# A change to a kernel

A Trainium2 kernel in Tile. Each change is traced through the code before it is run; then its result is given, and at the end why.

## The inputs

From the reference program:

~~~python
D_MODEL = 1024
BATCH = 1
SEQ = 256
DEPTH = 1
CTX_LEN = 256
GRID_W = 64
EPS = 1e-6
N_MOD = 6
GDN_HEADS = 8
GDN_HEAD_DIM = 128
GDN_WIDTH = GDN_HEADS * GDN_HEAD_DIM
GDN_CHUNK = 64
CONV_SIZE = 3
GLA_HEADS = 4
GLA_KEY_DIM = D_MODEL // 2
GLA_VALUE_DIM = D_MODEL
GLA_DK = GLA_KEY_DIM // GLA_HEADS
GLA_DV = GLA_VALUE_DIM // GLA_HEADS
GLA_GATE_RANK = 16
GLA_GATE_NORMALIZER = 16.0
GLA_CHUNK = 64
N_EXPERTS = 32
TOP_K = 4
D_EXPERT = D_MODEL
SWIGLU_LIMIT = 7.0
SWIGLU_ALPHA = 1.702
MOE_BLOCK = 128
IN_SPLITS = (GDN_WIDTH, GDN_WIDTH, GDN_WIDTH, GDN_WIDTH, 2 * GDN_HEADS, 2 * GDN_HEADS,
             GLA_KEY_DIM, GLA_KEY_DIM, GLA_VALUE_DIM, GLA_VALUE_DIM, 2 * GLA_GATE_RANK, 2 * D_MODEL)
D_IN = 4 * GDN_WIDTH + 4 * GDN_HEADS + 2 * GLA_KEY_DIM + 2 * GLA_VALUE_DIM + 2 * GLA_GATE_RANK + 2 * D_MODEL
F32 = jnp.float32
_first_inputs = first_inputs
_narrow_inputs = first_inputs
D_MIX = D_MODEL
N_HEADS_A = 8
HEAD_DIM_A = 64
Q_BLOCK = 128
N_HEADS_B = 8
def setup_inputs(seed=0):
    out = dict(first_inputs(seed))
    for name, value in second_inputs(seed + 1).items():
        if name != "x":
            out[name + "_2"] = value
    return out
def setup_inputs(seed=0):
    import zlib
    import numpy as np
    out = dict(_drawn_inputs(seed))
    spreads = {}
    factors = {'q_lat_norm_2': 4.714, 'conv_b_2': 6.953}
    for name, (base, spread) in spreads.items():
        noise = np.random.default_rng([zlib.crc32(name.encode()), seed]).standard_normal(out[name].shape)
        drawn = base * np.exp(spread * noise) if base else spread * noise
        out[name] = __import__('jax').numpy.asarray(drawn.astype(out[name].dtype))
    for name, factor in factors.items():
        out[name] = (out[name] * factor).astype(out[name].dtype)
    return out
~~~

## The kernel

This version passes the check below. Parts that the changes do not touch are left out, as marked.

~~~python
import itertools
from contextlib import ExitStack, nullcontext
import concourse.bass as bass
import concourse.tile as tile
from concourse import mybir
F32 = mybir.dt.float32
F32R = mybir.dt.float32r
I32 = mybir.dt.int32
U32 = mybir.dt.uint32
AF = mybir.ActivationFunctionType
OP = mybir.AluOpType
PSUM = bass.MemoryType.PSUM
DRAM = bass.MemoryType.DRAM
P = 128
# ... lines 15 to 20 left out
    K = Ctx()
    K.tc, K.nc, K.I, K.es = tc, tc.nc, I, es
    nc = K.nc
    K.const = es.enter_context(tc.tile_pool(name="const", reuse_waits="tile", bufs=1))
    K.dram = es.enter_context(tc.tile_pool(name="scratch", bufs=1, space=DRAM))
    c = K.const
    jp = c.tile([P, P], F32, name="jp")
    nc.gpsimd.iota(jp, pattern=[[1, P]], base=0, channel_multiplier=-1, allow_small_or_imprecise_dtypes=True)
    K.ident = c.tile([P, P], F32, name="ident")
    nc.vector.tensor_scalar(K.ident, jp, 0.0, None, op0=OP.is_equal)
    K.upT = c.tile([P, P], F32, name="upT")
    nc.vector.tensor_scalar(K.upT, jp, 0.0, None, op0=OP.is_ge)
    K.loT = c.tile([P, P], F32, name="loT")
    nc.vector.tensor_scalar(K.loT, jp, 0.0, None, op0=OP.is_le)
    K.ones = c.tile([P, P], F32, name="ones")
    nc.vector.memset(K.ones, 1.0)
    return K
def split(K, src, hi, lo, lo_eng=None):
    K.nc.scalar.activation(hi, src, AF.Copy)
    (lo_eng or K.nc.vector).tensor_sub(lo, src, hi)
# ... lines 41 to 54 left out
    for _ in range(3):
# ... lines 56 to 75 left out
def pre(K, dbg=None):
# ... lines 77 to 79 left out
    K.psum_es = ExitStack()
    psum = K.psum_es.enter_context(tc.tile_pool(name="psum", reuse_waits="tile", bufs=1, space=PSUM))
    K.psum = psum
# ... lines 83 to 94 left out
    K.nmg = vecs[:, 16:24]
    K.gateb = vecs[:, 24:32]
    K.outg = c.tile([P, 3], F32, name="outg")
# ... lines 98 to 106 left out
    K.wsp = es.enter_context(tc.tile_pool(name="wsp", reuse_waits="tile", bufs=1))
# ... lines 108 to 115 left out
    K.csP = csP
    K.modT = c.tile([P, 2, 2, 8], F32, name="modT")
    K.modD = K.dram.tile([2, 2048], F32, name="modD")
# ... lines 119 to 149 left out
    K.h_es = ExitStack()
# ... lines 151 to 153 left out
    K.hh, K.hl = hh, hl
# ... lines 155 to 170 left out
    K.sc1 = c.tile([P, 2, 8], F32, name="sc1")
# ... lines 172 to 181 left out
    K.ring = ring
    K.early = early
    K.early_es = pe
    K.pre_es = es
    K.G = G
    K.mod_steps = mod_steps
def bcast_rows(nc, eng, out, src, n, parts=P):
    eng.dma_start(out, dap(src, 0, [[0, parts], [1, n]]))
def gates(K, dbg=None):
    tc, nc, I, c, psum = K.tc, K.nc, K.I, K.pc, K.psum
    K.pads = []
    K.gdn_es = ExitStack()
# ... lines 194 to 200 left out
    K.npad = 0
    es = ExitStack()
    gp = es.enter_context(tc.tile_pool(name="gp", reuse_waits="tile", bufs=1, side="right"))
    K.taps = c.tile([P, 216], F32, name="taps")
# ... lines 205 to 220 left out
    K.gr = c.tile([64, 512], F32, name="gr")
# ... lines 222 to 227 left out
    K.beta = c.tile([P, 2, 4, 8], F32, name="beta")
# ... lines 229 to 263 left out
    pg = K.G()
    nc.tensor.matmul(pg[:, 0:32], K.upT, gs[:, 0], start=True, stop=False, skip_group_check=True)
    nc.tensor.matmul(pg[:, 32:64], K.loT, gs[:, 1], start=False, stop=True, skip_group_check=True)
    K.gc = c.tile([P, 64], F32, name="gc")
    nc.vector.tensor_copy(K.gc, pg[:, 0:64])
    K.ngc = c.tile([P, 64], F32, name="ngc")
# ... lines 270 to 274 left out
    K.gD = K.dram.tile([64, P], F32, name="gD")
    nc.sync.dma_start(K.gD, grow)
    sel = gp.tile([P, 2, P], F32, name="sel")
    nc.vector.tensor_copy(sel[:, 0, :], K.ident[:, 127:128].to_broadcast([P, P]))
    nc.vector.tensor_copy(sel[:, 1, :], K.ident[:, 0:1].to_broadcast([P, P]))
    pl = K.G()
    nc.tensor.matmul(pl[:, 0:32], sel[:, 0, :], K.gc[:, 0:32], start=True, stop=False, skip_group_check=True)
    nc.tensor.matmul(pl[:, 32:64], sel[:, 1, :], K.gc[:, 32:64], start=False, stop=True, skip_group_check=True)
    K.gl = c.tile([P, 64], F32, name="gl")
    nc.scalar.activation(K.gl, pl[:, 0:64], AF.Exp)
    K.kds = c.tile([P, 64], F32, name="kds")
    nc.vector.tensor_sub(K.kds, pl[:, 0:64], K.gc)
    nc.scalar.activation(K.kds, K.kds, AF.Exp)
    K.neg = c.tile([P, 64], F32, name="neg")
    nc.scalar.activation(K.neg, K.gc, AF.Exp)
    nc.vector.tensor_scalar(K.neg, K.neg, -1.0, None, op0=OP.mult)
    K.isd = c.tile([P, 2], F32, name="isd")
    for d in range(2):
        nc.vector.tensor_reduce(K.isd[:, d:d + 1],
                                K.ident.rearrange("p (h d x) -> p d h x", d=2, x=16)[:, d],
                                axis=mybir.AxisListType.XY, op=OP.add)
    es.close()
    K.gpool = K.gdn_es.enter_context(tc.tile_pool(name="gdn", reuse_waits="tile", bufs=1, side="right"))
    K.oaD = K.dram.tile([P, 8, 2, P], F32, name="oaD")
    K.aq = c.tile([P, 2, 8], F32, name="aq")
    K.ABt = K.gpool.tile([P, 2, 2, 2, 4, P], F32, name="AB")
    K.AB = [K.ABt[:, x] for x in range(2)]
    nc.gpsimd.memset(K.ABt, 0.0)
def conv_silu(K, src, n_tok, ct, out, eng):
    nc = K.nc
    pl, pc = K.pads[K.npad % 2]
# ... lines 306 to 323 left out
def wsplit(K, src, n, eng=None):
# ... lines 325 to 329 left out
def gdn_pair(K, pr):
# ... lines 331 to 343 left out
    for hh in range(2):
# ... lines 345 to 369 left out
        for t in range(2):
            nc.tensor.matmul(pn[:, t:t + 1], sq[:, t * P:(t + 1) * P], K.ones[:, 0:1], start=(t == 0), stop=(t == 1),
                             skip_group_check=True)
# ... lines 373 to 394 left out
    for hh, H in enumerate(heads):
        h = H.h
        pg = K.G()
# ... lines 398 to 428 left out
    X = gp.tile([P, 2, 512], F32, name="X", bufs=1)
# ... lines 430 to 446 left out
    nc.scalar.activation(X[:, 1].rearrange("p (b a) -> p b a", a=32), Y.rearrange("p a b -> p b a"), AF.Copy)
    for c in range(2):
        cs = slice(c * 64, c * 64 + 64)
        SQ.dma_start(solD[0, cs], X[cs, 0])
        SQ.dma_start(dap(solD, P * 512 + c * 512, [[1024, 64], [1, 512]]), X[cs, 1])
# ... lines 452 to 458 left out
    for hh, H in enumerate(heads):
        H.T = [K.AB[d][:, hh, d] for d in range(2)]
        H.U = [K.AB[1 - d][:, hh, d] for d in range(2)]
    yield
def gdn_levels(K, heads):
    nc, gp = K.nc, K.gpool
    mt, A = heads[0].mt2, K.AB
    def T(d, p, c, n):
        return A[d][p:p + n, :, d, :, c:c + n]
    def U(d, p, c, n):
        return A[1 - d][p:p + n, :, d, :, c:c + n]
    def bank():
        return K.psum.tile([P, 2, 4, 64], F32, name="sc", bufs=2)
    pairs = [(0, 0, 32), (0, 64, 96), (1, 32, 0), (1, 96, 64)]
    px = bank()
    for d, s, r in pairs:
        for h in range(2):
            for t in range(4):
                nc.tensor.matmul(px[r:r + 32, h, t, 0:32], mt[s:s + 32, h, d, t, r:r + 32], T(d, s, s, 32)[:, h, t],
                                 start=True, stop=True, skip_group_check=True)
# ... lines 479 to 482 left out
    for d, s, r in pairs:
        for h in range(2):
            for t in range(4):
                u = U(d, r, r, 32)[:, h, t]
                nc.tensor.matmul(pz[r:r + 32, h, t, 0:32], u, x[r:r + 32, h, t], start=True, stop=True, skip_group_check=True)
                nc.tensor.matmul(pw[s:s + 32, h, t, 0:32], x[r:r + 32, h, t], u, start=True, stop=True, skip_group_check=True)
    for d, s, r in pairs:
        nc.scalar.activation(A[d][r:r + 32, :, d, :, s:s + 32], pz[r:r + 32, :, :, 0:32], AF.Copy, scale=-1.0)
        nc.scalar.activation(A[1 - d][s:s + 32, :, d, :, r:r + 32], pw[s:s + 32, :, :, 0:32], AF.Copy, scale=-1.0)
    for d, s, r in ((0, 0, 64), (1, 64, 0)):
        px = bank()
        for h in range(2):
            for t in range(4):
                nc.tensor.matmul(px[r:r + 64, h, t], mt[s:s + 64, h, d, t, r:r + 64], T(d, s, s, 64)[:, h, t],
                                 start=True, stop=True, skip_group_check=True)
# ... lines 498 to 500 left out
        for h in range(2):
            for t in range(4):
                nc.tensor.matmul(pz[s:s + 64, h, t], x[r:r + 64, h, t], U(d, r, r, 64)[:, h, t],
                                 start=True, stop=True, skip_group_check=True)
        nc.scalar.activation(A[1 - d][s:s + 64, :, d, :, r:r + 64], pz[s:s + 64], AF.Copy, scale=-1.0)
def gdn_scan(K, heads):
# ... lines 507 to 511 left out
    S = [None] * 4
    for i in range(4):
# ... lines 514 to 517 left out
        else:
            pk = bank()
            for c, ((H, d), t) in enumerate(zip(chains, ts)):
                nc.tensor.matmul(pk[:, c, :], H.kT[:, t * P:(t + 1) * P], S[c], start=True, stop=True, skip_group_check=True)
            ws = []
            for c, ((H, d), t) in enumerate(zip(chains, ts)):
# ... lines 524 to 528 left out
        for c, ((H, d), t) in enumerate(zip(chains, ts)):
            nc.tensor.matmul(pv[:, c, :], H.U[d][:, t, :], ws[c], start=True, stop=True, skip_group_check=True)
        if i < 3:
            pS = bank()
            vks = []
            for c, ((H, d), t) in enumerate(zip(chains, ts)):
# ... lines 535 to 537 left out
        if i >= 2:
            vns = []
            for c, ((H, d), t) in enumerate(zip(chains, ts)):
# ... lines 541 to 543 left out
        if i < 3:
            for c, ((H, d), t) in enumerate(zip(chains, ts)):
                nc.tensor.matmul(pS[:, c, :], H.kt[:, t, :], vks[c], start=True, stop=True, skip_group_check=True)
        if i >= 2:
            for c, ((H, d), t) in enumerate(zip(chains, ts)):
                o = po[:, c // 2, t, :]
                nc.tensor.matmul(o, H.qg[:, d, t, :], S[c], start=(i == 2 and c == 0), stop=False, skip_group_check=True)
                nc.tensor.matmul(o, H.at[:, d, t, :], vns[c], start=False, stop=(i == 3 and c == 3), skip_group_check=True)
        if i < 3:
            for c in range(4):
                sn = gp.tile([P, P], F32, name="S", bufs=6)
                if i == 0:
                    nc.scalar.activation(sn, pS[:, c, :], AF.Copy)
                else:
                    nc.vector.scalar_tensor_tensor(sn, S[c], K.gl[:, cols[c]:cols[c] + 1], pS[:, c, :], op0=OP.mult, op1=OP.add)
                S[c] = sn
# ... lines 560 to 563 left out
def gdn(K, dbg=None):
    K.glaD = K.dram.tile([P, 4, 2816], F32, name="glaD")
    K.actD = K.dram.tile([P, 4, 2, 1024], F32, name="actD")
    K.mp = K.gpool
# ... lines 568 to 588 left out
def lat_act(K, i, cg):
    nc = K.nc
    th = K.wsp.tile([P, 2, 256], F32, name="la", bufs=2)
    st = K.wsp.tile([P, 2, 256], F32, name="la", bufs=2) if i < 2 else th
# ... lines 593 to 598 left out
def gla_proj(K, h, to=None):
    nc, psum = K.nc, K.psum
    D = K.glaD[:, h]
    def out(ps, n, c0):
# ... lines 603 to 607 left out
        t = K.wsp.tile([P, 512], F32, name="la", bufs=2)
# ... lines 609 to 617 left out
def gla_gates(K, b):
    nc, gp, I = K.nc, K.gpool, K.I
    if b == 0:
        K.wga = []
        for d, s in enumerate("fb"):
# ... lines 623 to 640 left out
    for i, l in enumerate(ls):
# ... lines 642 to 656 left out
def tok_proj(K, col, tiles, done):
# ... lines 658 to 664 left out
    pss = [K.psum.tile([P, 512], F32, name="pj", bufs=2) for _ in range(len(tiles) // 2)]
    for k4 in range(2):
        hi = K.wsp.tile([P, 4, 256], F32R, name="whi", bufs=2)
        lo = K.wsp.tile([P, 4, 256], F32R, name="wlo", bufs=2)
        split(K, ws[k4], hi, lo)
        for t in tiles:
            o = pss[t // 2][:, t % 2 * 256:t % 2 * 256 + 256]
            ts = slice(t * P, (t + 1) * P)
            for kk in range(4):
# ... lines 674 to 676 left out
                mm3(nc, o, K.hh[:, k, ts], K.hl[:, k, ts], hi[:, kk, :], lo[:, kk, :], first, last, skip_group_check=True)
    for t in tiles:
        done(t, pss[t // 2][:, t % 2 * 256:t % 2 * 256 + 256])
def gla(K, dbg=None):
# ... lines 681 to 688 left out
    K.ob = K.mo.tile([P, 2, 4, 256], F32, name="ob", tag="x1")
# ... lines 690 to 703 left out
    for h in range(4):
# ... lines 705 to 711 left out
        for d in range(2):
# ... lines 713 to 718 left out
            nc.vector.tensor_sub(x, g[:, 0:2], g[:, 0:2, :, ri:ri + 1].to_broadcast([P, 2, 2, 64]))
# ... lines 720 to 726 left out
            B = g[:, 0:2, bi[0], bi[1]:bi[1] + 1].to_broadcast([P, 2, 64])
# ... lines 728 to 737 left out
            nc.vector.tensor_sub(kd.rearrange("p t s i -> p t (s i)"), last.to_broadcast([P, 4, P]),
# ... lines 739 to 749 left out
            S = None
            for i in range(4):
                t = CH[d][i]
                if i >= 2:
                    pa = K.G()
                    for sb in range(2):
                        nc.tensor.matmul(pa[sb * 64:sb * 64 + 64, sb * 64:sb * 64 + 64], k1[:, t, sb, :], q1[:, t, sb, :],
                                         start=True, stop=True, skip_group_check=True)
                    nc.tensor.matmul(pa[s0 * 64:s0 * 64 + 64, s1 * 64:s1 * 64 + 64], xx[:, 1, t, :], xx[:, 0, t, :],
                                     start=False, stop=True, skip_group_check=True)
# ... lines 760 to 763 left out
                    nc.gpsimd.affine_select(out=a, in_=a, pattern=[[st, P]], compare_op=OP.is_ge, fill=0.0, base=0,
                                            channel_multiplier=-st)
                    o = po[:, t * 256:(t + 1) * 256]
                    nc.tensor.matmul(o, qg[:, t].rearrange("p s i -> p (s i)"), S, start=(d == 0 and i == 2), stop=False,
                                     skip_group_check=True)
                    nc.tensor.matmul(o, a, v[:, t, :], start=False, stop=(d == 1 and i == 3), skip_group_check=True)
                if i < 3:
                    pS = psum.tile([P, 512], F32, name="sc", bufs=2)
                    nc.tensor.matmul(pS[:, :256], kdt[:, i, :], v[:, t, :], start=True, stop=True)
                    sn = gp.tile([P, 256], F32, name="S", bufs=6)
                    if i == 0:
                        nc.scalar.activation(sn, pS[:, :256], AF.Copy)
                    else:
                        nc.vector.scalar_tensor_tensor(sn, S, gl[:, t:t + 1], pS[:, :256], op0=OP.mult, op1=OP.add)
                    S = sn
# ... lines 779 to 793 left out
def norm_a(K):
# ... lines 795 to 797 left out
    K.na = []
# ... lines 799 to 804 left out
    for t in range(2):
        for h4 in range(2):
            junk = K.wsp.tile([P, 512], F32, name="la", bufs=2)
# ... lines 808 to 816 left out
def merge(K, rc, dbg=None):
    tc, nc, I, psum, c = K.tc, K.nc, K.I, K.psum, K.const
    es = ExitStack()
    mp = es.enter_context(tc.tile_pool(name="merge", reuse_waits="tile", bufs=1, side="right"))
    K.mp = mp
    gt = mp.tile([P, 2, 1024], F32, name="gt")
    xl = mp.tile([P, 2, 1024], F32, name="xl")
    g1 = mp.tile([P, 1024], F32, name="g1")
    feats = [[mp.tile([P, 8, 256], F32R, name="yT0" + n) for n in "hl"]]
    y = mp.tile([P, 2, 1024], F32, name="y")
    feats.append([mp.tile([P, 8, 256], F32R, name="yT1" + n) for n in "hl"])
    K.wload = []
    wpools = iter(K.rings[:2] + [K.ring] * 3 + K.rings[2:7] + [K.ring] * 2)
    def out_proj(name, lhs_hi, lhs_lo, order, done):
        pss = {}
        for n, k4 in order:
            if n not in pss:
                pss[n] = [psum.tile([P, 512], F32, name=("pj", "sc")[n], bufs=2) for _ in range(2)]
            wpool = next(wpools)
            src = I[name][0, k4 * 512:(k4 + 1) * 512, n * 512:(n + 1) * 512].rearrange("(k p) n -> p k n", p=P)
            with tc.issue_after(K.wload[-1]) if K.wload else nullcontext():
                if wpool is K.ring:
                    ws = [wpool.tile([P, 2, 512], F32, name="w") for _ in range(2)]
# ... lines 840 to 847 left out
            for k2 in range(2):
                hi = K.wsp.tile([P, 2, 512], F32R, name="whi", bufs=2)
                lo = K.wsp.tile([P, 2, 512], F32R, name="wlo", bufs=2)
                split(K, ws[k2], hi, lo)
# ... lines 852 to 864 left out
    def to_feat(src, scale, yTh, yTl):
        for k in range(8):
# ... lines 867 to 871 left out
            nc.vector.scalar_tensor_tensor(yTl[:, k, :], p[:, :256], sc, yTh[:, k, :], op0=OP.mult, op1=OP.subtract)
        return yTh, yTl
    for br in range(2):
        if br:
            gt = mp.tile([P, 2, 1024], F32, name="gt")
        nc.gpsimd.dma_start(gt, K.actD[:, 2 + br])
        if br == 0:
# ... lines 879 to 882 left out
        def done(t, n, ps):
            ns = slice(n * 512, (n + 1) * 512)
            if br == 0:
# ... lines 886 to 889 left out
        out_proj(("w_out_a", "w_out_b")[br], *yT, N_OUTER, done)
    route_consts(K, rc)
    half = rc.tile([P, 1], F32, name="half")
    nc.vector.memset(half, 0.5)
    yT = to_feat(lambda t, k: y[:, t, k * P:(k + 1) * P], lambda k: half,
                 *(mp.tile([P, 8, 256], F32R, name="yT0" + n) for n in "hl"))
    nc.gpsimd.dma_start(xl, I["x"].rearrange("o (t p) d -> p (o t) d", p=P))
    nc.gpsimd.dma_start(g1, dap(K.modD, 0, [[0, P], [1, 1024]]))
    gf = mp.tile([P, 2, 1024], F32, name="gf", tag="gt")
    nc.gpsimd.dma_start(gf[:, 0, :], dap(K.modD, 2048, [[0, P], [1, 1024]]))
    bcast_rows(nc, nc.gpsimd, gf[:, 1, :], I["norm_ffn_g"], 1024)
    K.x1 = K.mo.tile([P, 2, 1024], F32, name="x1")
    K.h2 = K.mo.tile([P, 2, 1024], F32, name="h2")
    K.g2 = K.mo.tile([P, 512], F32, name="g2")
    for dh in range(2):
        nc.gpsimd.dma_start(K.g2[dh * 64:dh * 64 + 64, :], dap(K.modD, 3072 + dh * 512, [[0, 64], [1, 512]]))
    G = gf[:, 0, :]
    nc.vector.scalar_tensor_tensor(G, G, 1.0, gf[:, 1, :], op0=OP.add, op1=OP.mult)
    ss = K.ss2 = rc.tile([P, 2, 2], F32, name="ss2")
    K.sh2 = K.mo.tile([P, 1024], F32, name="rows", bufs=2)
# ... lines 910 to 913 left out
        nc.vector.tensor_add(K.x1[:, t, ns], K.x1[:, t, ns], xl[:, t, ns])
        nc.vector.tensor_mul(K.h2[:, t, ns], K.x1[:, t, ns], G[:, ns])
        nc.scalar.activation(gf[:, 1, ns], K.x1[:, t, ns], AF.Square, accum_out=ss[:, t, n:n + 1])
    out_proj("w_out", *yT, K_OUTER, done)
    if dbg and "h2" in dbg:
        nc.sync.dma_start(dbg["h2"].rearrange("(t p) d -> p t d", p=P), K.h2)
        nc.sync.dma_start(dbg["x1"].rearrange("(t p) d -> p t d", p=P), K.x1)
# ... lines 921 to 926 stand in the diff
    nc, I = K.nc, K.I
    def bank():
        return K.psum.tile([P, 512], F32, name="mod", bufs=1)
    post_vecs(K, rc, bank)
    wr = rc.tile([P, 8, NE], F32, name="wr")
# ... lines 932 to 945 stand in the diff
    ih = K.ident.rearrange("p (i h e) -> p i e h", i=2, h=2)
    nc.vector.tensor_add(sel, ih[:, 0], ih[:, 1])
    pb = bank()
# ... lines 949 to 955 stand in the diff
        def T(name, *shape, dt=F32):
# ... lines 957 to 963 stand in the diff
        self.h2T = [mp.tile([P, 8, P], F32, name="xT", bufs=2) for _ in range(2)]
    def logits(self, t, n):
        nc, K = self.nc, self.K
        p = self.psum.tile([P, 512], F32, name="y", bufs=2)
        for kk in range(4):
            nc.tensor.transpose(p[:, kk * P:(kk + 1) * P], K.h2[:, t, (n * 4 + kk) * P:(n * 4 + kk + 1) * P], K.ident)
        nc.scalar.activation(self.h2T[t][:, n * 4:n * 4 + 4, :], p.rearrange("p (k n) -> p k n", k=4), AF.Copy)
        for k in range(n * 4, n * 4 + 4):
            nc.tensor.matmul(self.pl[:, t * NE:(t + 1) * NE], self.h2T[t][:, k, :], K.rc[0][:, k, :],
                             start=(t == 0 and k == 0), stop=(t == 1 and k == 7), skip_group_check=True)
    def scale(self, t):
        nc, ss = self.nc, self.K.ss2
        sq = self.rc.tile([P, 1], F32, name="sq2", bufs=2)
        nc.vector.tensor_add(sq, ss[:, t, 0:1], ss[:, t, 1:2])
        nc.vector.tensor_scalar(sq, sq, 1.0 / 1024, EPS, op0=OP.mult, op1=OP.add)
        rsqrt(self.K, self.rc, self.rs2[:, t:t + 1], sq, 1)
    def scaled(self, t, n):
        K, ns = self.K, slice(n * 512, (n + 1) * 512)
        return self.nc.vector.scalar_tensor_tensor(K.h2[:, t, ns], K.h2[:, t, ns], self.rs2[:, t:t + 1], K.sh2[:, ns],
                                                   op0=OP.mult, op1=OP.add)
    def top(self, t):
        K, nc, lg, A = self.K, self.nc, self.lg[:, t, :], self.A[:, t, :]
        _, br, _, _, iof, _, _ = K.rc
        nc.vector.scalar_tensor_tensor(lg, self.pl[:, t * NE:(t + 1) * NE], self.rs2[:, t:t + 1], br, op0=OP.mult, op1=OP.add)
# ... lines 988 to 996 stand in the diff
            self.nc.tensor.matmul(self.pc[:, o * NE:(o + 1) * NE], a, self.A[:, t, :], start=(t == 0 and o == 0),
                                  stop=(t == 1 and o == 2), skip_group_check=True)
    def slots(self):
        nc, pc, slot = self.nc, self.pc, self.slot
        nc.vector.scalar_tensor_tensor(slot, pc[:, :2 * NE].rearrange("p (t e) -> p t e", t=2), 1.0, self.A, op0=OP.add,
                                       op1=OP.mult)
        nc.vector.tensor_scalar(slot, slot, 1.0, None, op0=OP.subtract)
    def weights(self):
# ... lines 1005 to 1008 left out
        nc.vector.tensor_mul(Pw, lg, self.A)
        nc.vector.tensor_reduce(ps, Pw, axis=mybir.AxisListType.X, op=OP.add)
        nc.vector.reciprocal(ps, ps)
        nc.vector.tensor_mul(Pw, Pw, ps[:, :, None].to_broadcast([P, 2, NE]))
        nc.vector.tensor_copy(cnt[:, :NE], pc[:, 2 * NE:3 * NE])
        nc.vector.tensor_reduce(self.cmax, pc[:, 2 * NE:3 * NE], axis=mybir.AxisListType.X, op=OP.max)
        nc.vector.tensor_copy(cnt[:, NE:], self.cmax)
def moe(K, rc, dbg=None):
    tc, nc, I, c = K.tc, K.nc, K.I, K.const
    es = ExitStack()
    psum = es.enter_context(tc.tile_pool(name="psum3", reuse_waits="tile", bufs=1, space=PSUM))
    mp = es.enter_context(tc.tile_pool(name="moe", reuse_waits="tile", bufs=1))
    h2, x1 = K.h2, K.x1
    def tr():
        return psum.tile([P, 512], F32, name="tr", bufs=1)
# ... lines 1024 to 1031 stand in the diff
    def load_to(n, pinned=False):
        while nload[0] < min(n, len(chunks)):
            e, kind, k = chunks[nload[0]]
            w = K.rings[nload[0] % len(K.rings)].tile([P, 2048], F32, name="w")
            if kind == "gu":
                dma = nc.sync.dma_start(w, I["w_gu"][0, e, k * P:(k + 1) * P, :])
            else:
                dma = nc.sync.dma_start(w.rearrange("p (k n) -> p k n", k=2),
# ... lines 1040 to 1048 left out
    wr, br, bgu, bdn, iof, ups, sel = K.rc
    R = router(K, rc, psum, mp)
# ... lines 1051 to 1053 left out
    K.rows2 = post_row(K, "final_norm_g"), post_row(K, "norm_mix_pre_2")
# ... lines 1055 to 1058 left out
    def expert_act(pg, pl):
        a = mp.tile([P, 512], F32, name="ga")
        nc.vector.tensor_scalar(a, pg, 7.0, None, op0=OP.min)
        th = mp.tile([P, 512], F32, name="th")
        nc.scalar.activation(th, a, AF.Tanh, scale=0.851)
        b = mp.tile([P, 512], F32, name="gb")
        nc.vector.tensor_scalar(b, pl, -7.0, 7.0, op0=OP.max, op1=OP.min)
        nc.vector.scalar_tensor_tensor(b, b, 1.0, a, op0=OP.add, op1=OP.mult)
        nc.vector.scalar_tensor_tensor(b, th, 1.0, b, op0=OP.add, op1=OP.mult)
        return b
    def act_T(b):
# ... lines 1070 to 1072 left out
        aT = mp.tile([P, 4, P], F32, name="aT", tag="th")
        nc.scalar.activation(aT, p.rearrange("p (f n) -> p f n", f=4), AF.Copy, scale=0.5)
        return aT
    xTs, PwT, outs = {}, {}, {}
    def gather(g):
        S = mp.tile([P, 2, 2, CAP], F32, name="S", bufs=2)
        SP = mp.tile([P, 2, 2, CAP], F32, name="SP", bufs=1)
        xT = mp.tile([P, 8, 2, CAP], F32, name="xT", bufs=2)
        xTs[g] = xT
# ... lines 1082 to 1088 stand in the diff
                R.scaled(1, 1)
            for k4 in range(2):
                p = tr() if g else psum.tile([P, 512], F32, name="y", bufs=2)
                for kk in range(4):
                    for t in range(2):
                        k = k4 * 4 + kk
                        nc.tensor.matmul(p[:, kk * P:kk * P + m * CAP], h2[:, t, k * P:(k + 1) * P],
                                         S[:, t, e0:e1].rearrange("p e c -> p (e c)"), start=(kk == 0 and t == 0),
                                         stop=(kk == 3 and t == 1), skip_group_check=True)
                nc.scalar.activation(xT[:, k4 * 4:k4 * 4 + 4, e0:e1],
                                     p.rearrange("p (k e c) -> p k e c", k=4, e=2)[:, :, :m], AF.Copy)
            if e0 == 0:
                yield
        w = mp.tile([P, 2, P], F32, name="PwT", bufs=3)
        PwT[g] = w
        for t in range(2):
            nc.vector.tensor_mul(SP[:, t], S[:, t], Pw[:, t, g * 2:g * 2 + 2, None].to_broadcast([P, 2, CAP]))
        p = tr()
        for t in range(2):
            nc.tensor.transpose(p[:, t * P:(t + 1) * P], SP[:, t].rearrange("p e c -> p (e c)"), K.ident)
        nc.scalar.activation(w, p[:, :2 * P].rearrange("p (t n) -> p t n", t=2), AF.Copy)
# ... lines 1110 to 1126 stand in the diff
                for half in range(2):
# ... lines 1128 to 1135 stand in the diff
            load_to(nload[0] + 1)
            for kk in range(2):
                k = k2 * 2 + kk
                for dh in range(2):
                    nc.tensor.matmul(po[dh * CAP:(dh + 1) * CAP, :], aT[:, k % 4, (k // 4) * CAP:(k // 4 + 1) * CAP],
                                     w[:, kk * 1024 + dh * 512:kk * 1024 + dh * 512 + 512],
                                     start=(k == 0), stop=(k == 7), skip_group_check=True)
        if e % 2 == 0:
            outs[e // 2] = mp.tile([P, 1024], F32, name="o", bufs=2)
        for dh in range(2):
            hs = slice(dh * CAP, (dh + 1) * CAP)
            nc.vector.tensor_mul(outs[e // 2][e % 2 * CAP:(e % 2 + 1) * CAP, dh * 512:(dh + 1) * 512], po[hs], K.g2[hs])
    def combine(es_):
        if es_[0] == 0:
            p = tr()
            P2 = mp.tile([P, 2, 4, NE], F32, name="P2", tag="S", bufs=2)
            nc.vector.tensor_copy(P2, Pw[:, :, None, :].to_broadcast([P, 2, 4, NE]))
            for t in range(2):
                nc.tensor.transpose(p[:, t * P:(t + 1) * P], P2[:, t].rearrange("p q e -> p (q e)"), K.ident)
            PT = mp.tile([P, 2, P], F32, name="PT", tag="S", bufs=2)
            nc.scalar.activation(PT, p[:, :256].rearrange("p (t n) -> p t n", t=2), AF.Copy)
            for q in range(2):
                hs = slice(q * 64, q * 64 + NE)
                tc.keep_in_program_order(nc.vector.tensor_mul(bdn[hs, :], bdn[hs, :], K.g2[hs, :]))
        for t in range(2):
            ps = [psum.tile([P, 512], F32, name="y", bufs=2) for _ in range(2)]
            if es_[0] == 0:
                for dh in range(2):
                    hs = slice(dh * 64, dh * 64 + NE)
                    nc.tensor.matmul(ps[dh], PT[hs, t, :], bdn[hs, :], start=True, stop=False)
            g, hs = es_[0] // 2, slice(es_[0] % 2 * CAP, (es_[-1] % 2 + 1) * CAP)
# ... lines 1167 to 1170 left out
    accs = {0: biases(0)}
# ... lines 1172 to 1174 left out
    R.scale(1)
    R.top(1)
    R.count()
    tc.keep_in_program_order(R.scaled(1, 0))
    R.slots()
    g0 = gather(0)
    next(g0)
    R.weights()
    for e in range(NE):
        expert(e)
        if e == 0:
            for _ in g0:
                pass
        if e == 30:
            K.ahead = {}
            for spec in ((0, 4, 1536, 512), (4, 4, 1536, 512), (0, 8, 2048, 160), (0, 8, 0, 256)):
                post_load(K, "w_in_2", *spec, ahead=True)
            over(K, mp, psum, tr, expert_act, act_T, cnt, slot, Pw, iof, add_y)
        if e == 2:
            tc.keep_in_program_order(nc.vector.tensor_mul(K.rows2[1], K.rows2[1], K.rows2[0]))
        for es_ in COMBINE.get(e, ()):
            combine(es_)
        if e % 2 == 0 and e + 2 < NE:
            for _ in gather(e // 2 + 1):
                pass
    es.close()
def over(K, mp, psum, tr, expert_act, act_T, cnt, slot, Pw, iof, add_y):
    tc, nc, I = K.tc, K.nc, K.I
    m = nc.values_load(cnt[0:1, NE:NE + 1], min_val=0, max_val=256)
    op = ExitStack()
    with tc.If(m > CAP):
        with tc.tile_pool(name="over", reuse_waits="tile", bufs=1) as vp:
            with tc.For_i(0, NE) as e:
                n = nc.values_load(cnt[0:1, bass.ds(e, 1)], min_val=0, max_val=256)
                with tc.If(n > CAP):
                    se = vp.tile([P, 2, 2], F32, name="se")
# ... lines 1211 to 1220 stand in the diff
                        p = tr()
                        for k in range(8):
                            for t in range(2):
                                nc.tensor.matmul(p[:, k * CAP:(k + 1) * CAP], K.h2[:, t, k * P:(k + 1) * P], S[:, t],
                                                 start=(k == 0 and t == 0), stop=(k == 7 and t == 1), skip_group_check=True)
                        nc.scalar.activation(xT, p.rearrange("p (k c) -> p k c", k=8), AF.Copy)
                        pg = psum.tile([P, 512], F32, name="pg", bufs=2)
                        pl = psum.tile([P, 512], F32, name="pl", bufs=2)
                        for k in range(8):
                            for pp, off in ((pg, 0), (pl, 1024)):
                                for half in range(2):
# ... lines 1232 to 1235 left out
                                    nc.tensor.matmul(pp[half * CAP:(half + 1) * CAP, :], xT[:, k, :], w,
                                                     start=(k == 0), stop=(k == 7), skip_group_check=True)
                        for pp, off in ((pg, 0), (pl, 1024)):
                            bias = vp.tile([P, 512], F32, name="o")
                            for half in range(2):
                                src = I["b_gu"][0, bass.ds(e, 1), off + half * 512:off + half * 512 + 512]
                                nc.sync.dma_start(bias[half * CAP:(half + 1) * CAP, :], src.to_broadcast([CAP, 512]))
                            nc.vector.tensor_add(pp, pp, bias)
                        aT = act_T(expert_act(pg, pl))
                        po = psum.tile([P, 512], F32, name="po", bufs=1)
                        for k in range(8):
                            for dh in range(2):
# ... lines 1248 to 1250 left out
                                nc.tensor.matmul(po[dh * CAP:(dh + 1) * CAP, :], aT[:, k % 4, (k // 4) * CAP:(k // 4 + 1) * CAP],
                                                 w, start=(k == 0), stop=(k == 7), skip_group_check=True)
                        o = vp.tile([P, 512], F32, name="o")
                        nc.vector.tensor_mul(o, po, K.g2)
                        for t in range(2):
# ... lines 1256 to 1259 left out
                            for dh in range(2):
                                hs = slice(dh * CAP, (dh + 1) * CAP)
# ... lines 1262 to 1265 left out
def post_consts():
# ... lines 1267 to 1272 left out
    cs = np.stack([np.cos(ang), np.sin(ang)], axis=1).astype(np.float32)
    return {"tab_dist": (-d).astype(np.float32), "tab_mult": lm, "tab_rope": cs}
def post_vecs(K, pool, tr):
# ... lines 1276 to 1280 left out
    for i, parts in enumerate(([kp("q_lat_norm_2"), kp("kv_lat_norm_2"), kp("conv_b_2")], [cw2[0:66]], [cw2[66:132]],
# ... lines 1282 to 1293 left out
    K.gq2, K.gkv2, K.cb2 = out[0][:, 0:3], out[0][:, 3:5], out[0][:, 5:49]
    K.sh2c = out[3]
    taps = [[o[:, i:i + 1] for i in range(66)] for o in out[1:3]]
    K.tap2 = [sum(taps, [])[i * 44:(i + 1) * 44] for i in range(3)]
def post_row(K, name, n=1024):
# ... lines 1299 to 1301 left out
def post_row_pair(K, a, b):
    r = K.mo.tile([P, 1024], F32, name="rows", bufs=2)
    for i, n in enumerate((a, b)):
# ... lines 1305 to 1307 left out
    K.rn = getattr(K, "rn", -1) + 1
    return K.rings[K.rn % 7].tile([P, 2048], F32, name="w")
def post_load(K, name, k0, kc, col, n, ahead=False):
    key = name, k0, kc, col, n
    if key in K.ahead:
        return K.ahead.pop(key)
# ... lines 1314 to 1316 left out
    if ahead:
        K.ahead[key] = w, wv
    return w, wv
def post(K, dbg=None):
    tc, nc, I, c = K.tc, K.nc, K.I, K.const
    es = ExitStack()
    psum = es.enter_context(tc.tile_pool(name="psum4", bufs=1, space=PSUM, reuse_waits="tile"))
    sp = es.enter_context(tc.tile_pool(name="post", bufs=1, reuse_waits="tile"))
    wsp = es.enter_context(tc.tile_pool(name="wsp2", bufs=1, reuse_waits="tile"))
# ... lines 1326 to 1331 left out
    def rstd(parts, D):
        ss = small(len(parts))
        for i, a in enumerate(parts):
# ... lines 1335 to 1344 left out
    def feat(xs, n, hi, lo, t, k0, tag, scale=None):
        for k in range(0, n, 4):
            p = bank(tag)
            for i in range(4):
# ... lines 1349 to 1351 left out
                else:
                    nc.tensor.matmul(o, a, scale, start=(i == 0), stop=(i == 3), skip_group_check=True)
            pv = p.rearrange("p (k n) -> p k n", k=4)
            ks, ts = slice(k0 + k, k0 + k + 4), slice(t * P, (t + 1) * P)
            nc.scalar.activation(hi[:, ks, ts], pv, AF.Copy)
            nc.vector.tensor_sub(lo[:, ks, ts], pv, hi[:, ks, ts])
    def wpair(n):
        return (wsp.tile([P, n], F32R, name="whi", tag="whi", bufs=K.wpair_n),
                wsp.tile([P, n], F32R, name="wlo", tag="wlo", bufs=K.wpair_n))
    def ring():
        return post_ring(K)
    def tok_mm(name, k_n, col, n, hi, lo, outs):
        kk = 2048 // n
        for k0 in range(0, k_n, kk):
            kc = min(kk, k_n - k0)
            w, _ = post_load(K, name, k0, kc, col, n)
            k2 = 0
            while k2 < kc:
                s = min(1024 // n, kc - k2)
                h_, l_ = wpair(1024)
                split(K, w[:, k2 * n:(k2 + s) * n], h_[:, :s * n], l_[:, :s * n])
# ... lines 1373 to 1389 left out
    s1, s2, r1, r2, rr = (sp.tile([P, 2], F32, name="st", bufs=5) for _ in range(5))
# ... lines 1391 to 1405 left out
    for t in range(2):
        dg = sp.tile([P, P], F32, name="dg", bufs=2)
        nc.vector.tensor_scalar(dg, K.ident, rr[:, t:t + 1], None, op0=OP.mult)
        nc.tensor.matmul(prr[:, t * P:(t + 1) * P], K.ones, dg, start=(t == 0), stop=(t == 1), skip_group_check=True)
# ... lines 1410 to 1422 left out
    for col, n in ((1536, 512), (2048, 160)):
        ps = [bank("pj") for _ in range(2)]
# ... lines 1425 to 1429 left out
    for c0, n, g, k0 in ((0, 3, K.gq2, 0), (384, 2, K.gkv2, 3)):
# ... lines 1431 to 1437 left out
        for k in range(n):
# ... lines 1439 to 1442 left out
            nc.vector.scalar_tensor_tensor(cl[:, k0 + k, :], p[:, :256], g[:, k:k + 1], ch[:, k0 + k, :], op0=OP.mult,
                                           op1=OP.subtract)
    qk = ap.tile([P, 8, 256], F32, name="qk")
    for j2 in range(4):
        _, wv = post_load(K, "w_in_2", 0, 8, j2 * 256, 256)
        for jj in range(2):
# ... lines 1449 to 1451 left out
            split(K, wv[:, :, jj * P:(jj + 1) * P], hv, lv)
# ... lines 1453 to 1457 left out
    ps = [bank("pj") for _ in range(2)]
# ... lines 1459 to 1461 left out
    def attend(br, h, po, den, qT, kT, vv):
        ps = bank("sc")
        for t in range(2):
            nc.tensor.matmul(ps[:, t * 256:(t + 1) * 256], qT[:, t * P:(t + 1) * P], kT, start=(t == 0), stop=(t == 1),
                             skip_group_check=True)
# ... lines 1467 to 1469 left out
        if br == 0:
# ... lines 1471 to 1476 left out
        nc.vector.tensor_reduce(nm, src, axis=mybir.AxisListType.X, op=OP.max)
# ... lines 1478 to 1487 left out
        for t in range(2):
            for j in range(2):
                nc.tensor.matmul(po[:, t, h % 4, :], pT[:, j, t * P:(t + 1) * P], vv[:, j, :],
                                 start=(h % 4 == 0 and t == 0 and j == 0), stop=(h % 4 == 3 and t == 1 and j == 1),
                                 skip_group_check=True)
    def branch(br, args, oo, halves=range(2)):
        for h4 in halves:
            po = psum.tile([P, 2, 4, 64], F32, name="po", bufs=2)
            den = ap.tile([P, 2, 4], F32, name="den", bufs=2)
            for h in range(h4 * 4, h4 * 4 + 4):
                attend(br, h, po, den, *args(h))
            nc.vector.reciprocal(den, den)
            c0 = h4 * 256
            for t in range(2):
                nc.vector.tensor_mul(oo[:, t, c0:c0 + 256].rearrange("p (h n) -> p h n", n=64), po[:, t],
                                     den[:, t, :, None].to_broadcast([P, 4, 64]))
    gab = post_row_pair(K, "out_norm_a_2", "out_norm_b_2")
    gffn = row("norm_ffn_pre_2")
    def branch_feat(br, oo, tag):
        g = gab[:, br * 512:(br + 1) * 512]
        for t in range(2):
# ... lines 1509 to 1512 left out
            feat(xs, 4, hi, lo, t, br * 4, tag)
# ... lines 1514 to 1530 left out
    for hh in range(2):
        hs = slice(hh * 4, hh * 4 + 4)
        ps = [bank("pj") for _ in range(2)]
# ... lines 1534 to 1536 left out
        ps = [bank("pj") for _ in range(2)]
# ... lines 1538 to 1542 left out
        for t in range(2):
            cos = rope[:, t, 0, None, :].to_broadcast([P, 4, 16])
            sin = rope[:, t, 1, None, :].to_broadcast([P, 4, 16])
            do_rope(qc[:, t, hs, 64:80], qc[:, t, hs, 80:96], cos, sin, qc[:, t, hs, 64:80], qc[:, t, hs, 80:96], 4)
            if hh == 0:
# ... lines 1548 to 1550 left out
                nc.vector.tensor_copy(kc[:, t, :, 64:96], kr[:, None, :].to_broadcast([P, HA, 32]))
    def args1(h):
        qkT = ap.tile([96, 2, 256], F32, name="qkT", bufs=2)
        p = bank("pj")
        for i, src in enumerate((qc, kc)):
# ... lines 1556 to 1564 left out
    def accs(tags):
        return [[psum.tile([P, 512], F32, name=tags[n], bufs=2) for n in range(2)] for t in range(2)]
    def down_w(name, k2, pairs):
# ... lines 1568 to 1570 left out
        for kk in range(2):
            split(K, w[:, kk * 1024:(kk + 1) * 1024], *pairs[kk])
        return pairs
    def down(acc, name, k2, lhs_hi, lhs_lo):
        pairs = down_w(name, k2, [wpair(1024) for _ in range(2)])
# ... lines 1576 to 1581 left out
    def down_last(acc, name, k2, lhs, pairs):
        pairs = down_w(name, k2, pairs[:2]) + down_w(name, k2 + 1, pairs[2:])
        for t in range(2):
            ts = slice(t * P, (t + 1) * P)
            for n in range(2):
                ns = slice(n * 512, (n + 1) * 512)
                for k, (h_, l_) in enumerate(pairs):
# ... lines 1589 to 1599 left out
    acc = accs(("pj", "sc"))
# ... lines 1601 to 1603 left out
    for i, n in enumerate(("norm_mix_post_2", "norm_ffn_post_2")):
# ... lines 1605 to 1625 left out
        nc.vector.tensor_scalar(dg, K.ident, r, None, op0=OP.mult)
# ... lines 1627 to 1641 left out
    acc = accs(("po", "sc"))
    w3 = I["w_up_2"].rearrange("o (k p) n -> p (o k) n", p=P)
    prev = None
    for c2 in range(11):
        us = {}
        for gv in range(2):
# ... lines 1648 to 1650 left out
            for cc in range(2):
# ... lines 1652 to 1654 left out
                split(K, wv[:, :, cc * P:(cc + 1) * P], hv, lv)
# ... lines 1656 to 1666 left out
        for cc in range(2):
# ... lines 1668 to 1670 left out
            split(K, g, gh[:, cc, :], gl[:, cc, :])
# ... lines 1672 to 1675 left out
    pairs = [wpair(1024) for _ in range(2)] + [tiles[:2], tiles[2:]]
# ... lines 1677 to 1689 left out
def build(tc, I, out):
    with ExitStack() as es:
        K = setup(tc, I, es)
        K.out = out
# ... lines 1694 to 1698 left out
        K.mo = es.enter_context(tc.tile_pool(name="mo", reuse_waits="tile", bufs=1, side="right"))
        K.wpair_n = 2
        K.rings = []
# ... lines 1702 to 1709 left out
        rc = ex.enter_context(tc.tile_pool(name="rc", reuse_waits="tile", bufs=1, side="right"))
# ... lines 1711 to 1713 left out
        for _ in range(9):
# ... lines 1715 to 1742 left out
~~~

## The check

Each version is built for the chip and then run in the instruction-level simulator with its race detector on. The run must end, and the outputs must be finite and agree with the reference within bounds. A version can fail by a data race, a semaphore race, a deadlock, NaN or inf, wrong values, a read of memory that it has not written, or a refusal by the build. The simulator fills memory that was never written with NaN and refuses most reads of bytes that still belong to an earlier tile. Tile gives a tile its slot at its first write; tiles of one tag take their slots in the order in which the code first writes them, while other ready work may be reordered; a deadlock over slots is found when the kernel is built.

## Change 1, to the kernel above

~~~diff
--- before.py
+++ after.py
@@ -921,6 +921,7 @@
     es.close()
 NE = 32
 CAP = 64
+ALONE = 0, 31
 COMBINE = {e: [(e - 3, e - 2)] for e in range(3, 30, 2)}
 COMBINE.update({30: [(28, 29), (30,)], 31: [(31,)]})
 def route_consts(K, rc):
@@ -932,14 +933,16 @@
     nc.gpsimd.dma_start(wr, I["w_router"].rearrange("o (k p) e -> p (o k) e", p=P))
     br = rc.tile([P, NE], F32, name="br")
     bcast_rows(nc, nc.gpsimd, br, I["b_router"], NE)
-    bgu = rc.tile([P, 512], F32, name="bgu")
+    bgu = K.wsp.tile([P, 512], F32, name="la", bufs=2)
     for q in range(4):
         nc.gpsimd.dma_start(bgu[q * NE:(q + 1) * NE, :], I["b_gu"][0, :, q * 512:(q + 1) * 512])
+    bgh, bgl = (rc.tile([P, 512], F32R, name=n) for n in ("bgh", "bgl"))
+    split(K, bgu, bgh, bgl)
     bdn = rc.tile([P, 512], F32, name="bdn")
     for q in range(2):
         nc.gpsimd.dma_start(bdn[q * 64:q * 64 + NE, :], I["b_down"][0, :, q * 512:(q + 1) * 512])
-    iof = rc.tile([P, 256], F32, name="iof")
-    nc.gpsimd.iota(iof, pattern=[[1, 256]], base=0, channel_multiplier=0, allow_small_or_imprecise_dtypes=True)
+    iof = rc.tile([P, CAP], F32, name="iof")
+    nc.gpsimd.iota(iof, pattern=[[1, CAP]], base=0, channel_multiplier=0, allow_small_or_imprecise_dtypes=True)
     ups = rc.tile([P, P], F32, name="ups")
     nc.vector.tensor_sub(ups, K.upT, K.ident)
     sel = rc.tile([P, NE, 2], F32, name="sel")
@@ -949,7 +952,7 @@
     for k in range(8):
         nc.tensor.matmul(pb[:, :NE], K.sh2c[:, k:k + 1].to_broadcast([P, P]), wr[:, k, :], start=(k == 0), stop=(k == 7))
     nc.vector.tensor_add(br, pb[:, :NE], br)
-    K.rc = wr, br, bgu, bdn, iof, ups, sel
+    K.rc = wr, br, (bgh, bgl), bdn, iof, ups, sel
 class router:
     def __init__(self, K, rc, psum, mp):
         self.K, self.nc, self.rc, self.psum, self.mp = K, K.nc, rc, psum, mp
@@ -957,7 +960,7 @@
             return rc.tile([P, *shape], dt, name=name)
         self.lg, self.m8, self.idx, self.idf = T("lg", 2, NE), T("top", 2, 8), T("idx", 2, 8, dt=U32), T("idf", 2, 8)
         self.A, self.slot, self.Pw, self.ps = T("A", 2, NE), T("slot", 2, NE), T("Pw", 2, NE), T("ps", 2)
-        self.eq, self.rs2 = T("eq", 2, 4, NE), T("rs2", 2)
+        self.eq, self.rs2 = T("eq", 4, NE), T("rs2", 2)
         self.cnt, self.cmax = T("cnt", NE + 1, dt=I32), T("cmax", 1)
         self.pl = psum.tile([P, 512], F32, name="po", bufs=1)
         self.pc = psum.tile([P, 512], F32, name="tr", bufs=1)
@@ -988,9 +991,9 @@
         nc.vector.max(out=self.m8[:, t, :], in_=lg)
         nc.vector.max_index(out=self.idx[:, t, :], in_max=self.m8[:, t, :], in_values=lg)
         nc.vector.tensor_copy(self.idf[:, t, :], self.idx[:, t, :])
-        nc.vector.tensor_tensor(self.eq[:, t], iof[:, None, :NE].to_broadcast([P, 4, NE]),
+        nc.vector.tensor_tensor(self.eq, iof[:, None, :NE].to_broadcast([P, 4, NE]),
                                 self.idf[:, t, :4, None].to_broadcast([P, 4, NE]), op=OP.is_equal)
-        return nc.vector.tensor_reduce(A, self.eq[:, t].rearrange("p j e -> p e j"), axis=mybir.AxisListType.X, op=OP.add)
+        return nc.vector.tensor_reduce(A, self.eq.rearrange("p j e -> p e j"), axis=mybir.AxisListType.X, op=OP.add)
     def count(self):
         K, ups = self.K, self.K.rc[5]
         for t, o, a in ((0, 0, ups), (0, 1, K.ones), (0, 2, K.ones), (1, 1, ups), (1, 2, K.ones)):
@@ -1024,8 +1027,10 @@
     wq = {}
     chunks = []
     for e in range(NE):
-        for k in range(8):
+        for k in range(0 if e in ALONE else 2, 8):
             chunks.append((e, "gu", k))
+        if e + 1 < NE and e + 1 not in ALONE:
+            chunks += [(e + 1, "gu", 0), (e + 1, "gu", 1)]
         for k in range(4):
             chunks.append((e, "dn", k))
     nload = [0]
@@ -1082,7 +1087,7 @@
         for e0, e1 in ((0, 1), (1, 2)) if g == 0 else ((0, 2),):
             m = e1 - e0
             for t in range(2):
-                nc.vector.tensor_tensor(S[:, t, e0:e1], iof[:, None, :CAP].to_broadcast([P, m, CAP]),
+                nc.vector.tensor_tensor(S[:, t, e0:e1], iof[:, None, :].to_broadcast([P, m, CAP]),
                                         slot[:, t, g * 2 + e0:g * 2 + e1, None].to_broadcast([P, m, CAP]), op=OP.is_equal)
             if (g, e0) == (0, 0):
                 R.scaled(0, 1)
@@ -1110,17 +1115,20 @@
     def biases(e):
         pg = psum.tile([P, 512], F32, name="pg", bufs=2)
         pl = psum.tile([P, 512], F32, name="pl", bufs=2)
-        se = mp.tile([P, 2, CAP], F32, name="se", bufs=2)
+        se = mp.tile([P, 2, CAP], F32R, name="se", bufs=2)
         nc.gpsimd.tensor_copy(se, sel[:, e, :, None].to_broadcast([P, 2, CAP]))
         for i, pp in enumerate((pg, pl)):
             q = slice(i * 2 * NE, (i + 1) * 2 * NE)
-            nc.tensor.matmul(pp, se[q].rearrange("p h c -> p (h c)"), bgu[q, :], start=True, stop=False,
-                             skip_group_check=True)
+            for j, part in enumerate(bgu):
+                nc.tensor.matmul(pp, se[q].rearrange("p h c -> p (h c)"), part[q, :], start=(j == 0), stop=False,
+                                 skip_group_check=True)
         return pg, pl
-    def expert(e):
+    def up(e, ks):
         xT = xTs[e // 2][:, :, e % 2, :]
-        pg, pl = accs.pop(e) if e in accs else biases(e)
-        for k in range(8):
+        if e not in accs:
+            accs[e] = biases(e)
+        pg, pl = accs[e]
+        for k in ks:
             w = wq.pop((e, "gu", k))
             load_to(nload[0] + 1)
             for pp, off in ((pg, 0), (pl, 1024)):
@@ -1128,8 +1136,15 @@
                     hs = slice(half * CAP, (half + 1) * CAP)
                     nc.tensor.matmul(pp[hs, :], xT[:, k, :], w[:, off + half * 512:off + half * 512 + 512],
                                      start=False, stop=(k == 7), skip_group_check=True)
-        b = expert_act(pg, pl)
+    def expert(e):
+        up(e, range(0 if e in ALONE else 2, 8))
+        ahead = e + 1 < NE and e + 1 not in ALONE
+        b = expert_act(*accs.pop(e))
+        if ahead:
+            up(e + 1, (0,))
         aT = act_T(b)
+        if ahead:
+            up(e + 1, (1,))
         po = psum.tile([P, 512], F32, name="po", bufs=1)
         for k2 in range(4):
             w = wq.pop((e, "dn", k2))
@@ -1211,10 +1226,11 @@
                     nc.vector.tensor_copy(se[:, :, 0:1], slot[:, :, bass.ds(e, 1)])
                     nc.vector.tensor_copy(se[:, :, 1:2], Pw[:, :, bass.ds(e, 1)])
                     for b in range(1, 4):
+                        nc.vector.tensor_scalar(se[:, :, 0:1], se[:, :, 0:1], float(CAP), None, op0=OP.subtract)
                         S = vp.tile([P, 2, CAP], F32, name="S")
                         SP = vp.tile([P, 2, 2, CAP], F32, name="SP")
                         for t in range(2):
-                            nc.vector.tensor_scalar(S[:, t], iof[:, b * CAP:(b + 1) * CAP], se[:, t, 0:1], None, op0=OP.is_equal)
+                            nc.vector.tensor_scalar(S[:, t], iof, se[:, t, 0:1], None, op0=OP.is_equal)
                             nc.vector.tensor_scalar(SP[:, t], S[:, t, None, :].to_broadcast([P, 2, CAP]), se[:, t, 1:2], None,
                                                     op0=OP.mult)
                         xT = vp.tile([P, 8, CAP], F32, name="xT")
~~~

### Trace

1. The diff, in order.
- `ALONE = 0, 31` is added.
- In `route_consts`, `bgu` becomes a `wsp` tile of tag `la` (bufs 2). It is split into F32R `bgh` and `bgl` in `rc`, and `iof` shrinks from 256 to CAP = 64 columns.
- `K.rc[2]` becomes the pair `(bgh, bgl)`.
- The router's `eq` loses its `t` dimension, and `top` follows.
- `chunks` places chunks 0 and 1 of the next expert's "gu" before this expert's "dn".
- `gather` reads `iof[:, None, :]`.
- `biases` makes `se` F32R and issues two matmuls per bank of tags `pg` and `pl`.
- `expert` is divided into `up(e, ks)` and the rest, with `up(e + 1, (0,))` before `act_T` and `up(e + 1, (1,))` after it.
- `over` subtracts CAP from `se[:, :, 0:1]` on each trip and compares with the short `iof`.

2. `bgu` in `wsp`. Is the pool still open, and are the bytes written before `split` reads them? `out_proj("w_out", ...)` takes `whi` and `wlo` from `K.wsp` after `route_consts`, so it is open. The four DMAs write partitions 0-31, 32-63, 64-95 and 96-127, all 512 columns, before `split(K, bgu, bgh, bgl)`. The tile is 2048 bytes per partition, the same as `junk` of tag `la`. Every byte that `split` reads has a writer.

3. Space in `rc`: bgu -2048, bgh and bgl +4096, iof -768, eq -512, which is +768 bytes per partition. The pool total cannot be formed from the printed lines, and the growth is small.

4. `iof` readers: `top` takes `:NE` (32 of 64), `gather` takes 64, and `over` now takes 64. For b = 1 `se` holds slot - 64, for b = 2 slot - 128, for b = 3 slot - 192. Each is compared with 0..63, which matches the old ranges 64..127, 128..191 and 192..255. A slot of -1 only goes further negative. The subtraction stands before the comparisons inside the `b` loop, so it happens once per block. Values agree.

5. `eq` shared by both `t`: `top(1)` overwrites what `top(0)`'s `tensor_reduce` reads. Both are on VectorE and touch one tile, so the write-after-read is tracked by Tile. The printed lines show no later reader of `eq`; lines 1005 to 1008 are left out.

6. `biases` with F32R: `se` is 0 or 1, exact in any rounding, written by `nc.gpsimd.tensor_copy` from SBUF to SBUF. `part[q, :]` is on partitions 0-63 or 64-127, the same as `se[q]`, and the output is 128 x 512 fp32, one bank. `start=(j == 0)` is true for `bgh` only, so `bgl` adds, and the later `start=False` matmuls add too. The Trainium skill's PSUM page says that a matmul without `first_mm` accumulates where the bit is set, and the first one sets it over the whole bank here. The sum is hi + lo of the bias.

7. Chunk order against consumption.
- e = 0: loads gu 0..7 of expert 0, gu 0 and 1 of expert 1, dn 0..3 of expert 0. `expert(0)` pops `up(0, range(0, 8))`, then (1,"gu",0), (1,"gu",1), then dn. Same order.
- e = 15: loads gu 2..7 of 15, gu 0 and 1 of 16, dn of 15. `expert(15)` pops `range(2, 8)`, then 16's two, then dn. Same.
- e = 30: 31 is in ALONE, so gu 2..7 then dn; e = 31 takes gu 0..7. Total 384, as before.

The ring rotation therefore sees loads in the order of the pops.

8. PSUM for `up(e + 1, ...)`: `pg` and `pl` have two slots each. While `expert_act` reads the pair of e, `biases(e + 1)` takes the other. The pair of e + 2 is first written after `accs.pop(e + 1)` has gone to `expert_act`, and it waits only for the readers of e, which come earlier in the code. At e = 30 no pair is open when `over` takes its own. No slot cycle appears.

9. Does `xTs[(e + 1) // 2]` hold data when `up(e + 1, ...)` reads it? For odd e: e = 1 reads `xTs[1]`, filled by `gather(1)`, which runs after `expert(0)`. e = 15 reads `xTs[8]`, gathered after `expert(14)`. e = 29 reads `xTs[15]`, gathered after `expert(28)`. For even e ≥ 2 the pair was fully gathered earlier, because `for _ in gather(e // 2 + 1)` runs the generator to its end.

10. The even case left is e = 0, with g = 0. There `for e0, e1 in ((0, 1), (1, 2)) if g == 0` makes two passes. In the first, m = 1 and `nc.scalar.activation(xT[:, k4 * 4:k4 * 4 + 4, e0:e1], ...)` writes `xT[:, :, 0:1]` only, for k4 = 0 and 1. Then `if e0 == 0: yield` stops the generator. The driver calls `next(g0)` once, then `R.weights()`, then `expert(0)`. The second pass, which writes `xT[:, :, 1:2]`, runs only in `if e == 0: for _ in g0: pass`, after `expert(0)` has returned.

11. Inside `expert(0)`: `ahead = e + 1 < NE and e + 1 not in ALONE` is 1 < 32 and 1 not in (0, 31), which is true. `up(1, (0,))` takes `xT = xTs[0][:, :, 1, :]` and issues four matmuls with stationary `xT[:, 0, :]`, which is column 1 of k = 0. `up(1, (1,))` does the same for k = 1. Could the later pass be ordered before them? It is traced after them, so Tile sees those writes as later than the reads and holds them back behind the reads. Could another line fill column 1? The printed writers of this tile are the activations of step 10, and the tile is made inside `gather(0)` in a pool opened in `moe`. Nothing closes this.

12. The bytes at `xT[:, 0:2, 1, :]` have no writer under this tile before eight TensorE matmuls read them. They are either NaN filler or still belong to an earlier tile. If they got through, pg and pl of expert 1 would carry NaN or stale numbers, but the read itself comes first.

13. Weighing. The F32R bias, the short `iof`, the shared `eq`, the chunk order and the PSUM slots hold on the printed lines. Keeping expert 0 out of being run ahead does not keep expert 1 out, while its half of the gather is still pending. That fault is certain on every schedule. The forecast is a refused read of unwritten or foreign bytes, met in `up(1, (0,))` within `expert(0)`. NaN downstream is only the follow-on.

Verdict before the run: it reads memory that it has not written, or goes out of bounds (chance of passing: 4 in 100).

### Result

The version read memory that it had not written, or went out of bounds.

~~~text
RuntimeError: Attempt to read data for sbuf tensor xT_7677 (id: 1104) accessed memory that's potentially conflicting with
  - xT_7572 (line 967, 
~~~

## Trying a fix

Steps 10 to 12 found it. `xT_7677` is `xTs[0]`, whose column 1 is unwritten; `xT_7572` is an earlier tile of tag `xT`, and line 967 is the router's `self.h2T` line in the changed version. The message is cut there. Expert 1 belongs in `ALONE`.

~~~diff
--- before.py
+++ after.py
@@ -922,5 +922,5 @@
 NE = 32
 CAP = 64
-ALONE = 0, 31
+ALONE = 0, 1, 31
 COMBINE = {e: [(e - 3, e - 2)] for e in range(3, 30, 2)}
 COMBINE.update({30: [(28, 29), (30,)], 31: [(31,)]})
~~~

`expert(0)` no longer calls `up(1, ...)`, so `expert(1)` first reads column 1 after `g0` is exhausted. `chunks` tests the same tuple: expert 1 keeps all eight "gu" chunks after expert 0's "dn", in pop order, still 384 in all. Experts 2 to 30 still run ahead from complete tiles. What remains is a second fault hidden behind the read, such as the F32R bias values or a left-out reader of `eq`; neither looks likely. Chance of passing: 88 in 100.

The patched version passed the check.

The run confirms that with expert 1 in `ALONE` the early read is gone and that no second fault stops the check; the patched version was not run on a chip. The patch cures the fault, since column 1 is now written before its first reader. It gives up one part of the change, running expert 1 ahead in `expert(0)`. The other hunks passed together, and none was tested alone.

## Why change 1 failed

The deciding rule is the stated check: most reads of bytes that still belong to an earlier tile are refused, and so is this one. Tile orders a read behind writes traced before it and cannot supply a write traced later. The kernel before the change began expert 1's matmuls in `expert(1)`, after `g0` was drained. On a chip (not run) the failing order would multiply old `h2T` values into expert 1's `pg` and `pl`, and nothing recomputes them.

The trace in hindsight. Steps 10 and 11 decided it, and both hold. Recounted for the failing version: 384 chunks (14 + 29 × 12 + 10 + 12), +768 bytes in `rc`, and eight matmuls. In the patched version the chunks are 12 + 14 + 28 × 12 + 10 + 12, again 384. Step 12 left open NaN filler or an earlier tile; the message settles the earlier tile, which the trace did not name. Step 5 rested partly on left-out lines, and the pool total of step 3 was not formed. The patched version keeps the F32R bias, the short `iof`, the shared `eq` and, from expert 2 to expert 30, the new chunk order, so the check accepts those in the simulator.

To carry over. When work for the next item is moved ahead of a half-run generator's drain, list which slices the passes already run have written, and compare them with the slices the moved work reads on the first trip.
